# A change to a kernel

A Trainium2 kernel in raw Bass. Each change is traced through the code before it is run; then its result is given, and at the end why.

## The inputs

From the reference program:

~~~python
D_MODEL = 1024
BATCH = 1
SEQ = 512
DEPTH = 2
CONV_CH = D_MODEL // 2
CONV_K = 3
SGU_WIDTH = D_MODEL // 2
SGU_GROUPS = 4
SGU_GROUP_CH = SGU_WIDTH // SGU_GROUPS
CHUNK = 128
ATT_HEADS = 8
HEAD_DIM = 64
ATT_WIDTH = ATT_HEADS * HEAD_DIM
Q_BLOCK = 128
N_BRANCH = 3
D_FF = ((8 * D_MODEL + 3 * 256 - 1) // (3 * 256)) * 256
IN_COLS = 3 * CONV_CH + 2 * SGU_WIDTH + 3 * ATT_WIDTH + N_BRANCH * D_MODEL
EPS = 1e-6
kernel_name = "hybrid_gated_conv_sgu_stickbreaking"
_drawn_inputs = setup_inputs
def setup_inputs(seed: int = 0) -> dict:
    key = jax.random.key(seed)
    ks = jax.random.split(key, 17)
    L, D = DEPTH, D_MODEL
    nrm = lambda k, shape, s: jax.random.normal(k, shape, jnp.float32) * s
    return {
        "x": jax.random.normal(ks[0], (BATCH, SEQ, D), jnp.float32),
        "mix_norm_g": 1.0 + nrm(ks[1], (L, D), 0.02),
        "w_in": nrm(ks[2], (L, D, IN_COLS), D ** -0.5),
        "b_gate": nrm(ks[3], (L, N_BRANCH * D), 0.02),
        "conv_w": nrm(ks[4], (L, CONV_K, CONV_CH), CONV_K ** -0.5),
        "conv_b": nrm(ks[5], (L, CONV_CH), 0.02),
        "sgu_ln_g": 1.0 + nrm(ks[6], (L, SGU_WIDTH), 0.02),
        "sgu_ln_b": nrm(ks[7], (L, SGU_WIDTH), 0.02),
        "sgu_w": nrm(ks[8], (L, SGU_GROUPS, CHUNK, CHUNK), CHUNK ** -0.5),
        "sgu_b": nrm(ks[9], (L, SGU_GROUPS, CHUNK), 0.02),
        "q_norm_g": 1.0 + nrm(ks[10], (L, HEAD_DIM), 0.02),
        "k_norm_g": 1.0 + nrm(ks[11], (L, HEAD_DIM), 0.02),
        "w_branch_out": nrm(ks[12], (L, N_BRANCH, CONV_CH, D), CONV_CH ** -0.5),
        "w_o": nrm(ks[13], (L, D, D), D ** -0.5),
        "ffn_norm_g": 1.0 + nrm(ks[14], (L, D), 0.02),
        "w_gate_up": nrm(ks[15], (L, D, 2 * D_FF), D ** -0.5),
        "w_down": nrm(ks[16], (L, D_FF, D), D_FF ** -0.5),
    }
def setup_inputs(seed=0):
    import zlib
    import numpy as np
    out = dict(_drawn_inputs(seed))
    spreads = {}
    factors = {'b_gate': 7.976,
     'conv_b': 3.722,
     'sgu_ln_g': 8.0,
     'sgu_ln_b': 8.0,
     'sgu_b': 6.004,
     'q_norm_g': 8.0,
     'k_norm_g': 8.0,
     'ffn_norm_g': 2.938}
    for name, (base, spread) in spreads.items():
        noise = np.random.default_rng([zlib.crc32(name.encode()), seed]).standard_normal(out[name].shape)
        drawn = base * np.exp(spread * noise) if base else spread * noise
        out[name] = __import__('jax').numpy.asarray(drawn.astype(out[name].dtype))
    for name, factor in factors.items():
        out[name] = (out[name] * factor).astype(out[name].dtype)
    return out
~~~

## The kernel

This version passes the check below. Parts that the changes do not touch are left out, as marked.

~~~python
from contextlib import ExitStack
import concourse.bass as bass
from concourse import mybir
P = 128
T = 512
NT = T // P
D = 1024
KD = D // P
L = 2
CH = D // 2
KC = CH // P
HD = 64
PAIRS = CH // (2 * HD)
DFF = 2816
KF = DFF // P
PARTS = [(0, 8), (8, 8), (16, 6)]
EPS = 1e-6
MASKED = -1e30
C_B, C_C, C_X, C_U, C_SV, C_Q, C_K, C_V, C_G = [CH * i for i in range(8)] + [8 * CH]
RAW = 4
AHEAD = 3
NB = 4
UP, UA, UM, UO = 10, 8 * 3 + 6, 4 * KD, KD
UF = [2 * n + KD for _, n in PARTS]
B_P, B_A, B_M, B_O = 0, UP, UP + UA, UP + UA + UM
B_F = [B_O + UO, B_O + UO + UF[0], B_O + UO + UF[0] + UF[1]]
UL = B_F[2] + UF[2]
assert UL % RAW == 0
R_GM, R_GF, R_BG, R_CW, R_CB, R_GQ, R_GK, NPAR = 0, 8, 16, 40, 52, 56, 57, 58
Z_BLOCKS = [(0, [0]), (1, [1, 3]), (2, [2])]
Z_AT = {0: 0, 1: 0, 3: 384, 2: 0}
S_AT = {0: 0, 1: 512, 3: 896, 2: 1024}
S_COLS = [(0, 512), (512, 512), (1024, 256)]
M_P, M_PAIR, M_PAIR_LAST = 5, 6, 3
M_LAYER = M_P + (PAIRS - 1) * M_PAIR + M_PAIR_LAST + 1
CHAINS = 2 + 2 * PAIRS
F32 = mybir.dt.float32
F32R = mybir.dt.float32r
ALU = mybir.AluOpType
ACT = mybir.ActivationFunctionType
class Units:
    def __init__(self, quad, off=0):
        self.quad, self.off = quad, off
    def count(self, c, credit=0):
        return self.quad * 4 + (self.off + c + 1 + credit)
    def round(self, c, step=1):
        return self.quad * step + ((self.off + c) // 4 + 1) * step
    def slot(self, c):
        return (self.off + c) % 4
def places(l):
    q = UL // 4
    return {
        "P": Units(l * q),
        "A": lambda j: Units(l * q + (B_A // 4) + j * 2, B_A % 4),
        "M": lambda m: Units(l * q + B_M // 4 + m),
        "O": lambda i: Units(l * q + B_O // 4 + i),
        "GU": lambda p, i: Units(l * q + B_F[p] // 4 + i),
        "WD": lambda p, i: Units(l * q + (B_F[p] + 2 * PARTS[p][1]) // 4 + i),
    }
def build(nc, x, mix_norm_g, w_in, b_gate, conv_w, conv_b, sgu_ln_g, sgu_ln_b, sgu_w, sgu_b,
          q_norm_g, k_norm_g, w_branch_out, w_o, ffn_norm_g, w_gate_up, w_down, out):
    ctx = ExitStack()
    with ctx:
        plan = [(nc.sbuf_base + 31) // 32 * 32]
        def sb(name, shape, dt=F32, at=None):
            size = 4
            for n in shape[1:]:
                size *= n
            if at is None:
                at = plan[0]
                plan[0] += (size + 31) // 32 * 32
            t = nc.alloc_sbuf_tensor_at(name, shape, dt, offset=at)
            offsets[name] = at
            return t
        offsets = {}
        def sem(name):
            return ctx.enter_context(nc.semaphore(name))
        xT = sb("xT", [P, KD, T])
        xg_hi = sb("xg_hi", [P, KD, T], F32R)
        xg_lo = sb("xg_lo", [P, KD, T], F32R)
        raw = [sb(f"raw{i}", [P, KD, P]) for i in range(RAW)]
        w_lo = [sb(f"w_lo{i}", [P, KD, P], F32R, at=offsets[f"raw{i}"]) for i in range(RAW)]
        w_hi = [sb(f"w_hi{i}", [P, KD, P], F32R) for i in range(RAW)]
        ident = sb("ident", [P, P])
        ones = sb("ones", [P, P])
        head_ones = sb("head_ones", [P, P])
        ident_r = sb("ident_r", [P, P], F32R)
        neg_tri = sb("neg_tri", [P, P], F32R)
        neg_ones = sb("neg_ones", [P, P], F32R)
# ... lines 90 to 97 left out
        gain0 = sb("gain0", [P, KD])
        ln_stats = sb("ln_stats", [P, NT, 6])
        ln_mv = sb("ln_mv", [P, NT, 2])
# ... lines 101 to 103 left out
        ln_rstd = sb("ln_rstd", [P, NT])
# ... lines 105 to 110 left out
        v_tok = sb("v_tok", [P, NT, CH], at=offsets["yc_hi"])
        ln_g = sb("ln_g", [P, CH], at=offsets["yc_lo"])
        ln_b = sb("ln_b", [P, CH], at=offsets["yc_lo"] + 4 * CH)
        sw_raw = sb("sw_raw", [P, KC, P], at=offsets["yc_lo"] + 8 * CH)
        gates = sb("gates", [P, KD, T])
        toks = gates[:, :, :].rearrange("p a b -> p (a b)").rearrange("p (n d) -> p n d", n=NT)
        S0 = sb("S0", [P, T])
        S1 = sb("S1", [P, T])
        S2 = sb("S2", [P, T])
        QT = sb("QT", [P, T])
        KT = sb("KT", [P, T])
        conv_in = sb("conv_in", [P, 2 + T])
        N0 = sb("N0", [P, T])
        N1 = sb("N1", [P, T])
# ... lines 125 to 142 left out
        bank = [ctx.enter_context(nc.psum_tensor(f"bank{i}", [P, T], F32)) for i in range(NB)]
        z = [ctx.enter_context(nc.psum_tensor(f"z{i}", [P, T], F32)) for i in range(3)]
        misc = ctx.enter_context(nc.psum_tensor("misc", [P, T], F32))
        bank_yb, bank_sq = z[0], z[1]
        sv_bank = [z[0], z[2], z[1]]
        raw_full = [sem(f"raw_full{i}") for i in range(RAW)]
        hi_done = sem("hi_done")
        lo_done = sem("lo_done")
        unit_done = sem("unit_done")
        bank_free = [sem(f"bank_free{i}") for i in range(NB)]
        passed = sem("passed")
        consts = sem("consts")
        ident_ok = sem("ident_ok")
        x_in = sem("x_in")
        par_in = sem("par_in")
        ln_in = sem("ln_in")
        sw_in = sem("sw_in")
        sw_masked = sem("sw_masked")
        par_ok = sem("par_ok")
        x_turned = sem("x_turned")
        x_new = sem("x_new")
        xg_hi_ok = sem("xg_hi_ok")
        xg_ok = sem("xg_ok")
# ... lines 166 to 169 left out
        misc_done = sem("misc_done")
        misc_free = sem("misc_free")
        sv_raw = sem("sv_raw")
        sv_ok = sem("sv_ok")
        sv_turned = sem("sv_turned")
        ln_var = sem("ln_var")
        ln_chain = sem("ln_chain")
        ln_pre = sem("ln_pre")
        ln_hi = sem("ln_hi")
# ... lines 179 to 182 left out
        qk_sq = sem("qk_sq")
# ... lines 184 to 215 left out
        act_pre = sem("act_pre")
        mid_hi_ok = sem("mid_hi_ok")
        mid_ok = sem("mid_ok")
        o_turned = sem("o_turned")
        o_act = sem("o_act")
        o_dve = sem("o_dve")
        stored = sem("stored")
        block = ctx.enter_context(nc.Block())
        @block.sync
        def _(sp):
            def cols(w, l, c0, r0=0, kc=KD):
                return w[l].rearrange("(c p) n -> p c n", p=P)[:, r0:r0 + kc, bass.ds(c0, P)]
            def load(at, c, src, kc=KD):
                sp.wait_ge(unit_done, at.count(c))
                sp.dma_start(raw[at.slot(c)][:, 0:kc, :], src).then_inc(raw_full[at.slot(c)], 16)
            sp.dma_start(toks, x.rearrange("b (n p) d -> p (b n) d", p=P)).then_inc(x_in, 16)
            sp.dma_start(par_rows[0:KD, :], mix_norm_g[0].rearrange("(a p) -> a p", p=P)).then_inc(x_in, 16)
            with sp.Fori(0, L) as l:
                pl = places(l)
                order = [C_SV, C_SV + P, C_SV + 2 * P, C_SV + 3 * P, C_Q, C_K] + [C_G + P * m for m in range(4, 8)]
                for c, c0 in enumerate(order):
                    load(pl["P"], c, cols(w_in, l, c0))
                    if c == 0:
                        sp.wait_ge(par_ok, l + 1)
                        sp.sem_inc(passed, 1)
                        rows = [(mix_norm_g[1 - l], R_GM, 8), (ffn_norm_g[l], R_GF, 8),
                                (b_gate[l], R_BG, 24), (conv_b[l], R_CB, 4)]
                        for src, r, n in rows:
                            sp.dma_start(par_rows[r:r + n, :], src.rearrange("(a p) -> a p", p=P)).then_inc(par_in, 16)
                        sp.dma_start(par_rows[R_CW:R_CW + 12, :],
                                     conv_w[l].rearrange("k (a p) -> (k a) p", p=P)).then_inc(par_in, 16)
                        for src, r in ((q_norm_g, R_GQ), (k_norm_g, R_GK)):
                            for h in range(2):
                                sp.dma_start(par_rows[r:r + 1, h * HD:(h + 1) * HD],
                                             src[l].rearrange("(a p) -> a p", a=1)).then_inc(par_in, 16)
                    if c == 1:
                        sp.dma_start(ln_g[:, :], sgu_ln_g[l].partition_broadcast(P)).then_inc(ln_in, 16)
                        sp.dma_start(ln_b[:, :], sgu_ln_b[l].partition_broadcast(P)).then_inc(ln_in, 16)
                        sp.dma_start(sgu_bias[:, :, :].rearrange("p g t -> p (g t)"),
                                     sgu_b[l].rearrange("g t -> (g t)").partition_broadcast(P)).then_inc(ln_in, 16)
                        sp.dma_start(sw_raw[:, :, :], sgu_w[l].rearrange("g t s -> t g s")).then_inc(sw_in, 16)
                def attention_loads(j, last):
                    at = pl["A"](j)
                    order = [C_V + P * j]
                    if not last:
                        order += [C_Q + P * (j + 1), C_K + P * (j + 1)]
                    order += [C_B + P * j, C_C + P * j, C_X + P * j, C_U + P * j, C_G + P * j]
                    for c, c0 in enumerate(order):
                        load(at, c, cols(w_in, l, c0))
# ... lines 265 to 295 left out
        def _(pool):
            def triangle(t, keep, fill, base, mult, step):
                nc.gpsimd.affine_select(out=t, in_=t, compare_op=keep, fill=fill, base=base,
                                        pattern=[[step, P]], channel_multiplier=mult)
            nc.gpsimd.memset(ident[:, :], 0.0)
            nc.gpsimd.memset(S0[:, 0:P], -1.0)
            nc.gpsimd.memset(S1[:, 0:P], 0.0)
            pool.drain()
            triangle(ident[:, :], ALU.not_equal, 1.0, 0, 1, -1)
            triangle(S0[:, 0:P], ALU.is_ge, 0.0, 0, 1, -1)
            triangle(S1[:, 0:P], ALU.is_gt, MASKED, 0, -1, 1)
            pool.drain()
            nc.gpsimd.memset(ones[:, :], 1.0).then_inc(ident_ok, 1)
            def square_sum(nth, c):
                pool.wait_ge(x_new, nth + 1)
                dst = sq_sum if c == 0 else sq_one
                nc.gpsimd.tensor_tensor(dst, xT[:, c, :], xT[:, c, :], ALU.mult)
                pool.drain()
                if c:
                    add = nc.gpsimd.tensor_tensor(sq_sum, sq_sum, sq_one, ALU.add)
                    if c == KD - 1:
                        add.then_inc(sq_ok, 1)
                    pool.drain()
            def head_square(nth, src, n_misc=None):
                pool.wait_ge(qk_raw, nth)
                if n_misc is not None:
                    pool.wait_ge(misc_done, n_misc)
                    pool.sem_inc(passed, 1)
                nc.gpsimd.tensor_tensor(S2[:, :], src[:, :], src[:, :], ALU.mult).then_inc(qk_sq, 1)
            for c in range(KD):
                square_sum(c, c)
            with pool.Fori(0, L) as l:
                pool.wait_ge(sw_in, l * 16 + 16)
                pool.sem_inc(passed, 1)
                for g in range(KC):
                    last = nc.gpsimd.affine_select(
                        out=sw_raw[:, g, :], in_=sw_raw[:, g, :], compare_op=ALU.is_ge, fill=0.0,
                        base=0, pattern=[[-1, P]], channel_multiplier=1)
                last.then_inc(sw_masked, 1)
                m0 = l * M_LAYER + 1
                head_square(l * 8 + 1, QT)
                head_square(l * 8 + 2, KT, m0 + 3)
                with pool.Fori(0, PAIRS - 1) as j:
                    m = m0 + j * M_PAIR + M_P
                    head_square(l * 8 + (j * 2 + 3), QT)
                    head_square(l * 8 + (j * 2 + 4), KT, m + 2)
                for half in range(2):
                    for c in range(KD):
                        square_sum(l * (2 * KD) + (KD * (half + 1) + c), c)
        @block.tensor
        def _(pe):
            mm = nc.tensor.matmul
            def unit(at, c, his, los, dsts=None, kc=KD, k0=0, ready=None):
                wh, wl = w_hi[at.slot(c)], w_lo[at.slot(c)]
                dsts = dsts or [bank[at.slot(c)]]
                per = kc // len(dsts)
                def w_hi_passes(k):
                    if ready:
                        pe.wait_ge(ready[0], ready[1] + (k + 1))
                    dst = dsts[k // per]
                    mm(dst[:, :], wh[:, k0 + k, :], his[k], start=(k % per == 0), stop=False)
                    mm(dst[:, :], wh[:, k0 + k, :], los[k], start=False, stop=False)
                def w_lo_pass(k):
                    return mm(dsts[k // per][:, :], wl[:, k0 + k, :], his[k], start=False, stop=(k % per == per - 1))
                pe.wait_ge(bank_free[at.slot(c)], at.round(c))
                pe.wait_ge(hi_done, at.count(c))
                late = 1 if ready else 0
                for k in range(kc - late):
                    w_hi_passes(k)
                pe.wait_ge(lo_done, at.count(c))
                for k in range(kc - late):
                    last = w_lo_pass(k)
                if late:
                    w_hi_passes(kc - 1)
                    last = w_lo_pass(kc - 1)
                last.then_inc(unit_done, 1)
            xh = [xg_hi[:, k, :] for k in range(KD)]
            xl = [xg_lo[:, k, :] for k in range(KD)]
            def turn(dst, src):
                for n in range(4):
                    last = nc.tensor.transpose(dst[:, n * P:(n + 1) * P], src(n), ident[:, :])
                return last
            def four_transposes(n_misc, src, what, value):
                pe.wait_ge(what, value)
                pe.wait_ge(misc_free, n_misc + 1)
                turn(misc, src).then_inc(misc_done, 1)
# ... lines 382 to 395 left out
            def cumulate(h3):
                pe.wait_ge(sp_lo, h3 + 3)
                for g, blocks in Z_BLOCKS:
                    for i in blocks:
                        for i2 in range(i, NT):
                            width = T - P * i2
                            at = Z_AT[i] + P * (i2 - i)
                            w = neg_tri if i2 == i else neg_ones
                            for s in (s_hi, s_lo):
                                last = mm(z[g][:, at:at + width], w[:, :], s[:, S_AT[i2]:S_AT[i2] + width],
                                          start=False, stop=(i2 == NT - 1), skip_group_check=True)
                    last.then_inc(cum_done, 1)
            def attend(h3, n_misc, v_count):
                pe.wait_ge(a_lo, h3 + 3)
                pe.wait_ge(v_ok, v_count)
                pe.wait_ge(misc_free, n_misc + 1)
                for i in range(NT):
                    width = T - P * i
                    dst = misc[:, P * i:T]
                    a = slice(S_AT[i], S_AT[i] + width)
                    mm(dst, v_hi[:, i, :], s_hi[:, a], start=(i == 0), stop=False, skip_group_check=True)
                    mm(dst, v_hi[:, i, :], s_lo[:, a], start=False, stop=False, skip_group_check=True)
                    last = mm(dst, v_lo[:, i, :], s_hi[:, a], start=False, stop=(i == NT - 1), skip_group_check=True)
                last.then_inc(misc_done, 1)
            def head_squares(n_misc, nth):
                pe.wait_ge(qk_sq, nth)
                pe.wait_ge(misc_free, n_misc + 1)
                mm(misc[:, :], head_ones[:, :], S2[:, :], start=True, stop=True).then_inc(misc_done, 1)
            def row_squares(nth):
                pe.wait_ge(sq_ok, nth)
                mm(bank_sq[:, :], ones[:, :], sq_sum, start=True, stop=True).then_inc(sq_done, 1)
            def mix(n_misc, j, n_slab):
                pe.wait_ge(slab_in, n_slab)
                pe.wait_ge(misc_free, n_misc + 1)
                for n in range(NT):
                    dst = misc[:, n * P:(n + 1) * P]
                    wh = sw_hi[:, bass.ds(j, 1), :].rearrange("p a t -> p (a t)")
                    wl = sw_lo[:, bass.ds(j, 1), :].rearrange("p a t -> p (a t)")
                    mm(dst, mix_hi[:, n, :], wh, start=True, stop=False)
                    mm(dst, mix_hi[:, n, :], wl, start=False, stop=False)
                    last = mm(dst, mix_lo[:, n, :], wh, start=False, stop=True)
                last.then_inc(misc_done, 1)
            pe.wait_ge(x_in, 32)
            pe.wait_ge(ident_ok, 1)
            nc.tensor.transpose(misc[:, 0:KD], par_rows[0:KD, :], ident[0:KD, 0:KD]).then_inc(misc_done, 1)
            for c in range(KD):
                if c >= NB:
                    pe.wait_ge(x_new, c - NB + 1)
                for n in range(NT):
                    last = nc.tensor.transpose(bank[c % NB][:, n * P:(n + 1) * P], toks[:, n, c * P:(c + 1) * P],
                                               ident[:, :])
                last.then_inc(x_turned, 1)
            pe.wait_ge(x_new, KD)
            pe.wait_ge(consts, 1)
            with pe.Fori(0, L) as l:
                pl = places(l)
# ... lines 452 to 457 left out
                pe.wait_ge(par_in, l * (9 * 16) + 9 * 16)
                pe.wait_ge(misc_free, m0 + 1)
                pe.sem_inc(passed, 1)
                nc.tensor.transpose(misc[:, 0:NPAR], par_rows[0:NPAR, :], ident[0:NPAR, 0:NPAR]).then_inc(misc_done, 1)
                unit(at, 3, xh, xl)
                unit(at, 4, xh, xl)
# ... lines 464 to 537 left out
                with pe.Fori(0, 2) as i:
                    for c in range(4):
                        unit(pl["O"](i), c, mh, ml, ready=(mid_ok, mids) if c == 0 else None)
                def gate_up(p, i, first=False):
                    at = pl["GU"](p, i)
                    for c in range(4):
                        unit(at, c, xh, xl, ready=(xg_ok, l * (2 * KD) + KD) if first and c == 0 else None)
                        if first and c == 1:
                            row_squares(l * 2 + 2)
# ... lines 547 to 552 left out
                        for c in range(4):
                            unit(pl["WD"](p, i), c, mh[:n], ml[:n], kc=n, k0=KD - n,
                                 ready=(mid_ok, mids + (KD + f0)) if c == 0 else None)
            pe.wait_ge(x_new, KD + 2 * KD * L)
            for n in range(NT):
                for half in range(2):
                    b = 2 * n + half
                    if b >= NB:
                        pe.wait_ge((o_act, o_dve)[half], n - 1)
                    for c in range(4):
                        last = nc.tensor.transpose(bank[b % NB][:, c * P:(c + 1) * P],
                                                   xT[:, 4 * half + c, n * P:(n + 1) * P], ident[:, :])
                    last.then_inc(o_turned, 1)
        @block.scalar
        def _(act):
            af = nc.scalar.activation
            def split_hi(at, c, kc=KD):
                act.wait_ge(raw_full[at.slot(c)], at.round(c, 16))
                af(w_hi[at.slot(c)][:, 0:kc, :], raw[at.slot(c)][:, 0:kc, :], ACT.Copy).then_inc(hi_done, 1)
            def rms_chain(nth, src, count, freed=None):
                act.wait_ge(chain_done, nth + 1)
                op = af(N0[:, :], src[:, :], ACT.Identity, scale=1.0 / count, bias=eps[:, 0:1])
                if freed is not None:
                    op.then_inc(freed, 1)
                act.drain()
                af(N1[:, :], N0[:, :], ACT.Ln)
                act.drain()
                af(N1[:, :], N1[:, :], ACT.Exp, scale=-0.5)
                act.drain()
                af(N2, N1[:, :], ACT.Square).then_inc(chain, 1)
            def xg_round(n_new, c, gain):
                act.wait_ge(x_new, n_new)
                af(xg_hi[:, c, :], xT[:, c, :], ACT.Copy, scale=gain).then_inc(xg_hi_ok, 1)
            def ln_exp_table():
                act.preload_act_table_set("natural_log_exp_and_others")
            def softplus_logs(h3):
                for g, (a, n) in enumerate(S_COLS):
                    act.wait_ge(z_done, h3 + (g + 1))
                    af(t_s[:, a:a + n], z[g][:, 0:n], ACT.Abs)
                act.drain()
                for g, (a, n) in enumerate(S_COLS):
                    af(t_s[:, a:a + n], t_s[:, a:a + n], ACT.Exp, scale=-1.0)
                act.drain()
                for g, (a, n) in enumerate(S_COLS):
                    af(t_s[:, a:a + n], t_s[:, a:a + n], ACT.Ln, bias=1.0).then_inc(z_ln, 1)
            def softplus_hi(h3):
                for g, (a, n) in enumerate(S_COLS):
                    act.wait_ge(sp_ok, h3 + (g + 1))
                    af(s_hi[:, a:a + n], t_s[:, a:a + n], ACT.Copy).then_inc(sp_hi, 1)
            def attention_exp(h3):
                for g, (a, n) in enumerate(S_COLS):
                    act.wait_ge(cum_done, h3 + (g + 1))
                    af(t_s[:, a:a + n], z[g][:, 0:n], ACT.Exp).then_inc(a_exp, 1)
                act.drain()
                for g, (a, n) in enumerate(S_COLS):
                    af(s_hi[:, a:a + n], t_s[:, a:a + n], ACT.Copy).then_inc(a_hi, 1)
            def yc_round(n_misc, j, e):
                rows = slice(HD * e, HD * e + HD)
                act.wait_ge(misc_done, n_misc + 1)
                af(yc_hi[rows, bass.ds(j, 1), :].rearrange("p a t -> p (a t)"), misc[rows, :], ACT.Copy).then_inc(yc_hi_ok, 1)
            def ln_round(l, n):
                act.wait_ge(ln_pre, l * NT + n + 1)
                af(yb_hi[:, :, n * P:(n + 1) * P], (S0, S1)[n % 2][:, :].rearrange("p (g c) -> p g c", g=KC),
                   ACT.Copy).then_inc(ln_hi, 1)
            act.wait_ge(consts, 1)
            start = Units(0)
            for c in range(AHEAD):
                split_hi(start, c)
            act.wait_ge(par_ok, 1)
            for c in range(KD):
                xg_round(c + 1, c, gain0[:, c:c + 1])
            with act.Fori(0, L) as l:
                pl = places(l)
                m0 = l * M_LAYER + 1
# ... lines 627 to 636 left out
                    if c >= 2:
                        split_hi(at, 3 + c)
                split_hi(at, 7)
                split_hi(at, 8)
                ln_exp_table()
                act.wait_ge(ln_var, l + 1)
                af(ln_v[:, :], ln_mv[:, :, 1:2].rearrange("p n a -> p (n a)"), ACT.Identity, bias=eps[:, 0:1])
                act.drain()
# ... lines 645 to 648 left out
                af(ln_t[:, :], ln_r[:, :], ACT.Square).then_inc(ln_chain, 1)
                act.wait_ge(misc_done, m0 + 3)
                rms_chain(nchain + 1, misc, HD, misc_free)
                split_hi(at, 9)
                act.wait_ge(qk_nrm, l * 8 + 1)
                af(q_hi[:, :], QT[:, :], ACT.Copy).then_inc(qk_hi, 1)
                act.wait_ge(misc_done, m0 + 4)
                rms_chain(nchain + 2, misc, HD, misc_free)
                ln_round(l, 0)
# ... lines 658 to 672 left out
                    def flat(t):
                        return t[:, bass.ds(j, 1), :].rearrange("p a t -> p (a t)")
                    def mix_slabs():
                        act.wait_ge(ln_ok, l * 4 + 4)
                        act.wait_ge(misc_done, m0 - 1)
                        for dst, src in ((mix_hi, yb_hi), (mix_lo, yb_lo)):
                            act.dma_start(dst[:, :, :].bitcast(F32),
                                          src[:, bass.ds(j, 1), :].rearrange("p a (n c) -> p (a n) c", n=NT).bitcast(F32)
                                          ).then_inc(slab_in, 16)
                    def ya_round():
                        act.wait_ge(ya_pre, pairs + 1)
                        af(flat(ya_hi), S1[:, :], ACT.Copy).then_inc(ya_hi_ok, 1)
                    def gelu_u():
                        act.wait_ge(u_raw, pairs + 1)
                        af(S2[:, :], S2[:, :], ACT.Gelu).then_inc(u_ok, 1)
                    def yb_round():
                        act.wait_ge(yb_pre, pairs + 1)
                        act.sem_inc(passed, 1)
                        af(flat(yb_hi), N0[:, :], ACT.Copy).then_inc(yb_hi_ok, 1)
# ... lines 692 to 746 left out
                    def sigmoid(s, gate, bias):
                        af(s[:, :], gate, ACT.Sigmoid, bias=par[:, bass.ds(m + (R_BG + bias * KD), 1)]).then_inc(g_sig, 1)
# ... lines 749 to 803 left out
                                xg_round(l * (2 * KD) + (i * 4 + (2 * KD + c + 1)), bass.ds(i * 4 + c, 1),
                                         par[:, bass.ds(i * 4 + (R_GM + c), 1)])
            for n in range(NT):
                act.wait_ge(o_turned, 2 * n + 1)
                af(toks[:, n, 0:T], bank[(2 * n) % NB][:, :], ACT.Copy).then_inc(o_act, 1)
        @block.vector
        def _(dve):
            tt, ts, stt = nc.vector.tensor_tensor, nc.vector.tensor_scalar, nc.vector.scalar_tensor_tensor
            copy = nc.vector.tensor_copy
            def split_lo(at, c, kc=KD):
                dve.wait_ge(hi_done, at.count(c))
                r, h, w = raw[at.slot(c)], w_hi[at.slot(c)], w_lo[at.slot(c)]
                tt(w[:, 0:kc, :], r[:, 0:kc, :], h[:, 0:kc, :].bitcast(F32), ALU.subtract).then_inc(lo_done, 1)
            def scaled(at, c, dst):
                dve.wait_ge(unit_done, at.count(c, RAW))
                return tt(dst, bank[at.slot(c)][:, :], rstd[:, :], ALU.mult).then_inc(bank_free[at.slot(c)], 1)
            def newton(nth, dst):
                dve.wait_ge(chain, nth + 1)
                stt(N2, N0[:, :], -0.5, N2, ALU.mult, ALU.mult)
                dve.drain()
                stt(dst, N2, 1.5, N1[:, :], ALU.add, ALU.mult).then_inc(chain_done, 1)
                dve.drain()
            def xg_rest(n_hi, c, gain):
                dve.wait_ge(xg_hi_ok, n_hi)
                stt(xg_lo[:, c, :], xT[:, c, :], gain, xg_hi[:, c, :].bitcast(F32), ALU.mult, ALU.subtract
                    ).then_inc(xg_ok, 1)
            def softplus_sum(h3):
                for g, (a, n) in enumerate(S_COLS):
                    dve.wait_ge(z_ln, h3 + (g + 1))
                    stt(t_s[:, a:a + n], z[g][:, 0:n], 0.0, t_s[:, a:a + n], ALU.max, ALU.add).then_inc(sp_ok, 1)
            def softplus_lo(h3):
                for g, (a, n) in enumerate(S_COLS):
                    dve.wait_ge(sp_hi, h3 + (g + 1))
                    tt(s_lo[:, a:a + n], t_s[:, a:a + n], s_hi[:, a:a + n].bitcast(F32), ALU.subtract).then_inc(sp_lo, 1)
            def attention_lo(h3):
                for g, (a, n) in enumerate(S_COLS):
                    dve.wait_ge(a_hi, h3 + (g + 1))
                    tt(s_lo[:, a:a + n], t_s[:, a:a + n], s_hi[:, a:a + n].bitcast(F32), ALU.subtract).then_inc(a_lo, 1)
            def yc_rest(nth, j, e):
                rows = slice(HD * e, HD * e + HD)
                dve.wait_ge(yc_hi_ok, nth + 1)
                flat = lambda t: t[rows, bass.ds(j, 1), :].rearrange("p a t -> p (a t)")
                tt(flat(yc_lo), misc[rows, :], flat(yc_hi).bitcast(F32), ALU.subtract).then_inc(yc_ok, 1)
                dve.drain()
                dve.sem_inc(misc_free, 1)
            def head_norm(nth_chain, s, gain):
                newton(nth_chain, N1[:, :])
                stt(s[:, :], s[:, :], gain, N1[:, :], ALU.mult, ALU.mult).then_inc(qk_nrm, 1)
            def head_rest(s, hi, lo, n_qk):
                dve.wait_ge(qk_hi, n_qk)
                tt(lo[:, :], s[:, :], hi[:, :].bitcast(F32), ALU.subtract).then_inc(qk_ok, 1)
            dve.sem_inc(unit_done, RAW)
            dve.sem_inc(a_exp, 3)
            dve.sem_inc(merged, 1)
            for s in (chain_done, misc_free, yb_bank_free):
                dve.sem_inc(s, 1)
            nc.vector.memset(eps[:, :], EPS)
            nc.vector.memset(conv_in[:, 0:2], 0.0)
            nc.vector.memset(head_ones[:, :], 0.0)
            nc.vector.memset(N0[:, 0:P], -1.0)
            dve.drain()
            nc.vector.memset(head_ones[0:HD, 0:HD], 1.0)
            nc.vector.memset(head_ones[HD:P, HD:P], 1.0)
            dve.wait_ge(ident_ok, 1)
            copy(ident_r[:, :], ident[:, :])
            copy(neg_tri[:, :], S0[:, 0:P])
            copy(mask_add[:, :], S1[:, 0:P])
            copy(neg_ones[:, :], N0[:, 0:P])
            dve.drain()
            dve.sem_inc(consts, 1)
            dve.wait_ge(misc_done, 1)
            copy(gain0[:, :], misc[:, 0:KD]).then_inc(par_ok, 1)
            dve.drain()
            dve.sem_inc(misc_free, 1)
            for c in range(KD):
                dve.wait_ge(x_turned, c + 1)
                copy(xT[:, c, :], bank[c % NB][:, :]).then_inc(x_new, 1)
                if c >= 1:
                    xg_rest(c, c - 1, gain0[:, c - 1:c])
            xg_rest(KD, KD - 1, gain0[:, KD - 1:KD])
            for b in range(NB):
                dve.sem_inc(bank_free[b], 1)
            start = Units(0)
            for c in range(AHEAD):
                split_lo(start, c)
            with dve.Fori(0, L) as l:
# ... lines 890 to 893 left out
                def layer_norm(n):
                    e = (S0, S1)[n % 2]
                    if n >= 2:
                        dve.drain()
                    ts(e[:, :], v_tok[:, n, :], ln_mv[:, n, 0:1], ln_rstd[:, n:n + 1], ALU.subtract, ALU.mult)
                    dve.drain()
                    tt(e[:, :], e[:, :], ln_g[:, :], ALU.mult)
                    dve.drain()
                    tt(e[:, :], e[:, :], ln_b[:, :], ALU.add).then_inc(ln_pre, 1)
                def layer_norm_lo(n):
                    dve.wait_ge(ln_hi, l * 4 + n + 1)
                    tt(yb_lo[:, :, n * P:(n + 1) * P], (S0, S1)[n % 2][:, :].rearrange("p (g c) -> p g c", g=KC),
                       yb_hi[:, :, n * P:(n + 1) * P].bitcast(F32), ALU.subtract).then_inc(ln_ok, 1)
                def keep_tokens(c, src):
                    return copy(v_tok[:, :, c * P:(c + 1) * P], src[:, :].rearrange("p (n c) -> p n c", n=NT))
                split_lo(at, 3)
                split_lo(at, 4)
                newton(nchain, rstd[:, :])
                for c in range(4):
# ... lines 913 to 915 left out
                    if c >= 2:
                        split_lo(at, c + 3)
                dve.wait_ge(misc_done, m0 + 1)
                copy(par[:, 0:NPAR], misc[:, 0:NPAR])
                dve.drain()
# ... lines 921 to 925 left out
                dve.drain()
                dve.sem_inc(qk_raw, 1)
                split_lo(at, 7)
                for c in range(3):
                    dve.wait_ge(sv_turned, l * 3 + c + 1)
                    keep_tokens(c, sv_bank[c])
                scaled(at, 5, KT[:, :])
                dve.drain()
                dve.sem_inc(qk_raw, 1)
                dve.wait_ge(misc_done, m0 + 2)
                keep_tokens(3, misc)
                dve.drain()
                dve.sem_inc(misc_free, 1)
                for n in range(NT):
                    nc.vector.bn_stats(ln_stats[:, n, :], v_tok[:, n, :])
                dve.drain()
# ... lines 942 to 983 left out
                    def flat(t):
                        return t[:, j1, :].rearrange("p a t -> p (a t)")
                    def tap(k):
                        return par[:, bass.ds(j + (R_CW + 4 * k), 1)]
                    def convolution():
                        dve.drain()
                        tt(conv_in[:, 2:2 + T], S1[:, :], S2[:, :], ALU.mult)
                        dve.drain()
                        ts(S1[:, :], conv_in[:, 2:2 + T], tap(2), par[:, bass.ds(j + R_CB, 1)], ALU.mult, ALU.add)
                        dve.drain()
                        stt(S1[:, :], conv_in[:, 1:1 + T], tap(1), S1[:, :], ALU.mult, ALU.add)
                        dve.drain()
                        stt(S1[:, :], conv_in[:, 0:T], tap(0), S1[:, :], ALU.mult, ALU.add)
                        dve.drain()
                        tt(S1[:, :], S1[:, :], S0[:, :], ALU.mult).then_inc(ya_pre, 1)
                    def ya_rest():
                        dve.wait_ge(ya_hi_ok, pairs + 1)
                        tt(flat(ya_lo), S1[:, :], flat(ya_hi).bitcast(F32), ALU.subtract).then_inc(ya_ok, 1)
                    def yb_rest():
                        dve.wait_ge(yb_hi_ok, pairs + 1)
                        tt(flat(yb_lo), N0[:, :], flat(yb_hi).bitcast(F32), ALU.subtract).then_inc(yb_ok, 1)
                    def v_rest():
                        dve.wait_ge(v_hi_ok, pairs + 1)
                        tt(v_lo[:, :, :], misc[:, :].rearrange("p (n c) -> p n c", n=NT), v_hi[:, :, :].bitcast(F32),
                           ALU.subtract).then_inc(v_ok, 1)
                        dve.drain()
                        dve.sem_inc(misc_free, 1)
# ... lines 1011 to 1077 left out
                def mixed(n_misc, j1):
                    dve.wait_ge(misc_done, n_misc + 1)
                    b = sgu_bias[:, j1, :].broadcast_to([P, NT, P])
                    tt(N0[:, :].rearrange("p (n t) -> p n t", n=NT), misc[:, :].rearrange("p (n t) -> p n t", n=NT),
                       b, ALU.add).then_inc(misc_free, 1)
                def with_u(pairs):
                    dve.drain()
                    dve.wait_ge(u_ok, pairs + 1)
                    tt(N0[:, :], N0[:, :], S2[:, :], ALU.mult).then_inc(yb_pre, 1)
# ... lines 1087 to 1129 left out
                def renew(at, c, i, prep, gain_row=0, news=0):
                    dve.wait_ge(unit_done, at.count(c, RAW))
                    xc = bass.ds(i * 4 + c, 1)
                    xs = xT[:, xc, :].rearrange("p a t -> p (a t)")
                    tt(xs, xs, bank[at.slot(c)][:, :], ALU.add).then_inc(bank_free[at.slot(c)], 1)
                    if prep:
                        dve.drain()
                        dve.sem_inc(x_new, 1)
                        dve.wait_ge(xg_hi_ok, news + (i * 4 + (c + 1)))
                        stt(xg_lo[:, xc, :].rearrange("p a t -> p (a t)"), xs, par[:, bass.ds(i * 4 + (gain_row + c), 1)],
                            xg_hi[:, xc, :].rearrange("p a t -> p (a t)").bitcast(F32), ALU.mult, ALU.subtract
                            ).then_inc(xg_ok, 1)
# ... lines 1142 to 1180 left out
                            renew(at, c, i, p == len(PARTS) - 1, R_GM, l * (2 * KD) + 2 * KD)
                            split_lo(at, c + 3)
            for n in range(NT):
                dve.wait_ge(o_turned, 2 * n + 2)
                copy(toks[:, n, T:2 * T], bank[(2 * n + 1) % NB][:, :]).then_inc(o_dve, 1)
def kernel(**inputs):
    import numpy as np
    import concourse.bacc as bacc
    from concourse.bass_utils import run_bass_kernel_spmd
    names = ["x", "mix_norm_g", "w_in", "b_gate", "conv_w", "conv_b", "sgu_ln_g", "sgu_ln_b", "sgu_w", "sgu_b",
             "q_norm_g", "k_norm_g", "w_branch_out", "w_o", "ffn_norm_g", "w_gate_up", "w_down"]
    nc = bacc.Bacc("TRN2", target_bir_lowering=False, num_devices=1)
    arrays, args = {}, []
    for name in names:
        a = np.ascontiguousarray(inputs[name])
        arrays[f"in_{name}"] = a
        args.append(nc.dram_tensor(f"in_{name}", a.shape, mybir.dt.from_np(a.dtype), kind="ExternalInput").ap())
    out = nc.dram_tensor("out_x", (1, T, D), F32, kind="ExternalOutput").ap()
    build(nc, *args, out)
    got = run_bass_kernel_spmd(nc, [arrays], core_ids=[0])
    return got.results[0]["out_x"]
~~~

## The check

Each version is built for the chip and then run in the instruction-level simulator with its race detector on. The run must end, and the outputs must be finite and agree with the reference within bounds. A version can fail by a data race, a semaphore race, a deadlock, NaN or inf, wrong values, a read of memory that it has not written, or a refusal by the build. The simulator fills memory that was never written with NaN and refuses most reads of bytes that still belong to an earlier tile. The race detector takes semaphore waits and drains, with what follows from them, as order. Queue order serves between TensorE's matmuls and transposes, except in the row-tile case below; on another engine it does not order a compute instruction's write after an earlier compute instruction's read, whatever the distance. It also counts as data races, when nothing orders them, two engines on one PSUM bank and 32-partition quadrant, reads included; two matmuls from different row tiles of one tiling mode into one bank and quadrant; and two Pool instructions in which different Q7 cores both read or both write the same 16 partitions, the cores being counted from each operand's start partition. A wait on an engine's compute instruction covers its earlier compute instructions. Most reads of SBUF or PSUM bytes last written under another tensor's name are refused, padding included.

## Change 1, to the kernel above

~~~diff
--- before.py
+++ after.py
@@ -83,7 +83,7 @@
         w_hi = [sb(f"w_hi{i}", [P, KD, P], F32R) for i in range(RAW)]
         ident = sb("ident", [P, P])
         ones = sb("ones", [P, P])
-        head_ones = sb("head_ones", [P, P])
+        head_ones = sb("head_ones", [P, P], F32R)
         ident_r = sb("ident_r", [P, P], F32R)
         neg_tri = sb("neg_tri", [P, P], F32R)
         neg_ones = sb("neg_ones", [P, P], F32R)
@@ -117,6 +117,8 @@
         S0 = sb("S0", [P, T])
         S1 = sb("S1", [P, T])
         S2 = sb("S2", [P, T])
+        sq_hi = sb("sq_hi", [P, T], F32R)
+        sq_lo = sb("sq_lo", [P, T], F32R, at=offsets["S2"])
         QT = sb("QT", [P, T])
         KT = sb("KT", [P, T])
         conv_in = sb("conv_in", [P, 2 + T])
@@ -145,6 +147,7 @@
         misc = ctx.enter_context(nc.psum_tensor("misc", [P, T], F32))
         bank_yb, bank_sq = z[0], z[1]
         sv_bank = [z[0], z[2], z[1]]
+        out_bank = [[*z, misc], bank]
         raw_full = [sem(f"raw_full{i}") for i in range(RAW)]
         hi_done = sem("hi_done")
         lo_done = sem("lo_done")
@@ -172,6 +175,7 @@
         sv_raw = sem("sv_raw")
         sv_ok = sem("sv_ok")
         sv_turned = sem("sv_turned")
+        sv_kept = sem("sv_kept")
         ln_var = sem("ln_var")
         ln_chain = sem("ln_chain")
         ln_pre = sem("ln_pre")
@@ -216,7 +220,8 @@
         act_pre = sem("act_pre")
         mid_hi_ok = sem("mid_hi_ok")
         mid_ok = sem("mid_ok")
-        o_turned = sem("o_turned")
+        o_turned0 = sem("o_turned0")
+        o_turned1 = sem("o_turned1")
         o_act = sem("o_act")
         o_dve = sem("o_dve")
         stored = sem("stored")
@@ -228,14 +233,17 @@
             def load(at, c, src, kc=KD):
                 sp.wait_ge(unit_done, at.count(c))
                 sp.dma_start(raw[at.slot(c)][:, 0:kc, :], src).then_inc(raw_full[at.slot(c)], 16)
-            sp.dma_start(toks, x.rearrange("b (n p) d -> p (b n) d", p=P)).then_inc(x_in, 16)
             sp.dma_start(par_rows[0:KD, :], mix_norm_g[0].rearrange("(a p) -> a p", p=P)).then_inc(x_in, 16)
+            x_toks = x.rearrange("b (n p) d -> p (b n) d", p=P)
+            for half in range(2):
+                cut = slice(half * D // 2, (half + 1) * D // 2)
+                sp.dma_start(toks[:, :, cut], x_toks[:, :, cut]).then_inc(x_in, 16)
             with sp.Fori(0, L) as l:
                 pl = places(l)
                 order = [C_SV, C_SV + P, C_SV + 2 * P, C_SV + 3 * P, C_Q, C_K] + [C_G + P * m for m in range(4, 8)]
                 for c, c0 in enumerate(order):
                     load(pl["P"], c, cols(w_in, l, c0))
-                    if c == 0:
+                    if c == 3:
                         sp.wait_ge(par_ok, l + 1)
                         sp.sem_inc(passed, 1)
                         rows = [(mix_norm_g[1 - l], R_GM, 8), (ffn_norm_g[l], R_GF, 8),
@@ -248,7 +256,7 @@
                             for h in range(2):
                                 sp.dma_start(par_rows[r:r + 1, h * HD:(h + 1) * HD],
                                              src[l].rearrange("(a p) -> a p", a=1)).then_inc(par_in, 16)
-                    if c == 1:
+                    if c == 4:
                         sp.dma_start(ln_g[:, :], sgu_ln_g[l].partition_broadcast(P)).then_inc(ln_in, 16)
                         sp.dma_start(ln_b[:, :], sgu_ln_b[l].partition_broadcast(P)).then_inc(ln_in, 16)
                         sp.dma_start(sgu_bias[:, :, :].rearrange("p g t -> p (g t)"),
@@ -321,7 +329,12 @@
                 if n_misc is not None:
                     pool.wait_ge(misc_done, n_misc)
                     pool.sem_inc(passed, 1)
-                nc.gpsimd.tensor_tensor(S2[:, :], src[:, :], src[:, :], ALU.mult).then_inc(qk_sq, 1)
+                nc.gpsimd.tensor_tensor(S2[:, :], src[:, :], src[:, :], ALU.mult)
+                nc.gpsimd.tensor_tensor(sq_hi[:, :], src[:, :], src[:, :], ALU.mult)
+                pool.drain()
+                nc.gpsimd.tensor_tensor(sq_lo[:, :], S2[:, :], sq_hi[:, :].bitcast(F32), ALU.subtract
+                                        ).then_inc(qk_sq, 1)
+            pool.wait_ge(consts, 1)
             for c in range(KD):
                 square_sum(c, c)
             with pool.Fori(0, L) as l:
@@ -420,7 +433,8 @@
             def head_squares(n_misc, nth):
                 pe.wait_ge(qk_sq, nth)
                 pe.wait_ge(misc_free, n_misc + 1)
-                mm(misc[:, :], head_ones[:, :], S2[:, :], start=True, stop=True).then_inc(misc_done, 1)
+                mm(misc[:, :], head_ones[:, :], sq_hi[:, :], start=True, stop=False)
+                mm(misc[:, :], head_ones[:, :], sq_lo[:, :], start=False, stop=True).then_inc(misc_done, 1)
             def row_squares(nth):
                 pe.wait_ge(sq_ok, nth)
                 mm(bank_sq[:, :], ones[:, :], sq_sum, start=True, stop=True).then_inc(sq_done, 1)
@@ -439,13 +453,14 @@
             pe.wait_ge(ident_ok, 1)
             nc.tensor.transpose(misc[:, 0:KD], par_rows[0:KD, :], ident[0:KD, 0:KD]).then_inc(misc_done, 1)
             for c in range(KD):
+                if c == KD // 2:
+                    pe.wait_ge(x_in, 48)
                 if c >= NB:
-                    pe.wait_ge(x_new, c - NB + 1)
+                    pe.wait_ge(xg_ok, c - NB + 1)
                 for n in range(NT):
                     last = nc.tensor.transpose(bank[c % NB][:, n * P:(n + 1) * P], toks[:, n, c * P:(c + 1) * P],
                                                ident[:, :])
                 last.then_inc(x_turned, 1)
-            pe.wait_ge(x_new, KD)
             pe.wait_ge(consts, 1)
             with pe.Fori(0, L) as l:
                 pl = places(l)
@@ -553,16 +568,13 @@
                         for c in range(4):
                             unit(pl["WD"](p, i), c, mh[:n], ml[:n], kc=n, k0=KD - n,
                                  ready=(mid_ok, mids + (KD + f0)) if c == 0 else None)
-            pe.wait_ge(x_new, KD + 2 * KD * L)
-            for n in range(NT):
-                for half in range(2):
-                    b = 2 * n + half
-                    if b >= NB:
-                        pe.wait_ge((o_act, o_dve)[half], n - 1)
+            for half in range(2):
+                pe.wait_ge(x_new, KD + 2 * KD * L - KD // 2 * (1 - half))
+                for n in range(NT):
                     for c in range(4):
-                        last = nc.tensor.transpose(bank[b % NB][:, c * P:(c + 1) * P],
+                        last = nc.tensor.transpose(out_bank[half][n][:, c * P:(c + 1) * P],
                                                    xT[:, 4 * half + c, n * P:(n + 1) * P], ident[:, :])
-                    last.then_inc(o_turned, 1)
+                    last.then_inc((o_turned0, o_turned1)[half], 1)
         @block.scalar
         def _(act):
             af = nc.scalar.activation
@@ -616,11 +628,13 @@
                    ACT.Copy).then_inc(ln_hi, 1)
             act.wait_ge(consts, 1)
             start = Units(0)
-            for c in range(AHEAD):
-                split_hi(start, c)
             act.wait_ge(par_ok, 1)
             for c in range(KD):
-                xg_round(c + 1, c, gain0[:, c:c + 1])
+                act.wait_ge(x_turned, c + 1)
+                af(xg_hi[:, c, :], bank[c % NB][:, :], ACT.Copy, scale=gain0[:, c:c + 1]).then_inc(xg_hi_ok, 1)
+                af(xT[:, c, :], bank[c % NB][:, :], ACT.Copy).then_inc(x_new, 1)
+                if c >= KD - AHEAD:
+                    split_hi(start, c - KD + AHEAD)
             with act.Fori(0, L) as l:
                 pl = places(l)
                 m0 = l * M_LAYER + 1
@@ -637,7 +651,17 @@
                     if c >= 2:
                         split_hi(at, 3 + c)
                 split_hi(at, 7)
+                def keep_tokens(c, src):
+                    return af(v_tok[:, :, c * P:(c + 1) * P], src[:, :].rearrange("p (n c) -> p n c", n=NT),
+                              ACT.Copy)
+                for c in range(3):
+                    act.wait_ge(sv_turned, l * 3 + c + 1)
+                    keep_tokens(c, sv_bank[c]).then_inc(sv_kept, 1)
                 split_hi(at, 8)
+                act.wait_ge(misc_done, m0 + 2)
+                keep_tokens(3, misc).then_inc(sv_kept, 1)
+                act.drain()
+                act.sem_inc(misc_free, 1)
                 ln_exp_table()
                 act.wait_ge(ln_var, l + 1)
                 af(ln_v[:, :], ln_mv[:, :, 1:2].rearrange("p n a -> p (n a)"), ACT.Identity, bias=eps[:, 0:1])
@@ -804,8 +828,8 @@
                                 xg_round(l * (2 * KD) + (i * 4 + (2 * KD + c + 1)), bass.ds(i * 4 + c, 1),
                                          par[:, bass.ds(i * 4 + (R_GM + c), 1)])
             for n in range(NT):
-                act.wait_ge(o_turned, 2 * n + 1)
-                af(toks[:, n, 0:T], bank[(2 * n) % NB][:, :], ACT.Copy).then_inc(o_act, 1)
+                act.wait_ge(o_turned0, n + 1)
+                af(toks[:, n, 0:T], out_bank[0][n][:, :], ACT.Copy).then_inc(o_act, 1)
         @block.vector
         def _(dve):
             tt, ts, stt = nc.vector.tensor_tensor, nc.vector.tensor_scalar, nc.vector.scalar_tensor_tensor
@@ -823,10 +847,6 @@
                 dve.drain()
                 stt(dst, N2, 1.5, N1[:, :], ALU.add, ALU.mult).then_inc(chain_done, 1)
                 dve.drain()
-            def xg_rest(n_hi, c, gain):
-                dve.wait_ge(xg_hi_ok, n_hi)
-                stt(xg_lo[:, c, :], xT[:, c, :], gain, xg_hi[:, c, :].bitcast(F32), ALU.mult, ALU.subtract
-                    ).then_inc(xg_ok, 1)
             def softplus_sum(h3):
                 for g, (a, n) in enumerate(S_COLS):
                     dve.wait_ge(z_ln, h3 + (g + 1))
@@ -859,16 +879,18 @@
                 dve.sem_inc(s, 1)
             nc.vector.memset(eps[:, :], EPS)
             nc.vector.memset(conv_in[:, 0:2], 0.0)
-            nc.vector.memset(head_ones[:, :], 0.0)
+            nc.vector.memset(N1[:, 0:P], 0.0)
             nc.vector.memset(N0[:, 0:P], -1.0)
             dve.drain()
-            nc.vector.memset(head_ones[0:HD, 0:HD], 1.0)
-            nc.vector.memset(head_ones[HD:P, HD:P], 1.0)
+            nc.vector.memset(N1[0:HD, 0:HD], 1.0)
+            nc.vector.memset(N1[HD:P, HD:P], 1.0)
             dve.wait_ge(ident_ok, 1)
             copy(ident_r[:, :], ident[:, :])
             copy(neg_tri[:, :], S0[:, 0:P])
             copy(mask_add[:, :], S1[:, 0:P])
             copy(neg_ones[:, :], N0[:, 0:P])
+            dve.drain()
+            copy(head_ones[:, :], N1[:, 0:P])
             dve.drain()
             dve.sem_inc(consts, 1)
             dve.wait_ge(misc_done, 1)
@@ -876,11 +898,10 @@
             dve.drain()
             dve.sem_inc(misc_free, 1)
             for c in range(KD):
-                dve.wait_ge(x_turned, c + 1)
-                copy(xT[:, c, :], bank[c % NB][:, :]).then_inc(x_new, 1)
-                if c >= 1:
-                    xg_rest(c, c - 1, gain0[:, c - 1:c])
-            xg_rest(KD, KD - 1, gain0[:, KD - 1:KD])
+                dve.wait_ge(x_new, c + 1)
+                stt(xg_lo[:, c, :], bank[c % NB][:, :], gain0[:, c:c + 1], xg_hi[:, c, :].bitcast(F32),
+                    ALU.mult, ALU.subtract).then_inc(xg_ok, 1)
+            dve.drain()
             for b in range(NB):
                 dve.sem_inc(bank_free[b], 1)
             start = Units(0)
@@ -895,17 +916,13 @@
                     e = (S0, S1)[n % 2]
                     if n >= 2:
                         dve.drain()
-                    ts(e[:, :], v_tok[:, n, :], ln_mv[:, n, 0:1], ln_rstd[:, n:n + 1], ALU.subtract, ALU.mult)
+                    stt(e[:, :], v_tok[:, n, :], ln_mv[:, n, 0:1], ln_g[:, :], ALU.subtract, ALU.mult)
                     dve.drain()
-                    tt(e[:, :], e[:, :], ln_g[:, :], ALU.mult)
-                    dve.drain()
-                    tt(e[:, :], e[:, :], ln_b[:, :], ALU.add).then_inc(ln_pre, 1)
+                    stt(e[:, :], e[:, :], ln_rstd[:, n:n + 1], ln_b[:, :], ALU.mult, ALU.add).then_inc(ln_pre, 1)
                 def layer_norm_lo(n):
                     dve.wait_ge(ln_hi, l * 4 + n + 1)
                     tt(yb_lo[:, :, n * P:(n + 1) * P], (S0, S1)[n % 2][:, :].rearrange("p (g c) -> p g c", g=KC),
                        yb_hi[:, :, n * P:(n + 1) * P].bitcast(F32), ALU.subtract).then_inc(ln_ok, 1)
-                def keep_tokens(c, src):
-                    return copy(v_tok[:, :, c * P:(c + 1) * P], src[:, :].rearrange("p (n c) -> p n c", n=NT))
                 split_lo(at, 3)
                 split_lo(at, 4)
                 newton(nchain, rstd[:, :])
@@ -926,16 +943,10 @@
                 dve.drain()
                 dve.sem_inc(qk_raw, 1)
                 split_lo(at, 7)
-                for c in range(3):
-                    dve.wait_ge(sv_turned, l * 3 + c + 1)
-                    keep_tokens(c, sv_bank[c])
                 scaled(at, 5, KT[:, :])
                 dve.drain()
                 dve.sem_inc(qk_raw, 1)
-                dve.wait_ge(misc_done, m0 + 2)
-                keep_tokens(3, misc)
-                dve.drain()
-                dve.sem_inc(misc_free, 1)
+                dve.wait_ge(sv_kept, l * 4 + 4)
                 for n in range(NT):
                     nc.vector.bn_stats(ln_stats[:, n, :], v_tok[:, n, :])
                 dve.drain()
@@ -1181,8 +1192,8 @@
                             renew(at, c, i, p == len(PARTS) - 1, R_GM, l * (2 * KD) + 2 * KD)
                             split_lo(at, c + 3)
             for n in range(NT):
-                dve.wait_ge(o_turned, 2 * n + 2)
-                copy(toks[:, n, T:2 * T], bank[(2 * n + 1) % NB][:, :]).then_inc(o_dve, 1)
+                dve.wait_ge(o_turned1, n + 1)
+                copy(toks[:, n, T:2 * T], out_bank[1][n][:, :]).then_inc(o_dve, 1)
 def kernel(**inputs):
     import numpy as np
     import concourse.bacc as bacc
~~~

### Trace

1. Hunks in order.
 - `head_ones` becomes F32R. New `sq_hi` (2 KiB); `sq_lo` lies on S2's bytes.
 - `out_bank = [[*z, misc], bank]`. New semaphores `sv_kept`, `o_turned0`, `o_turned1`; `o_turned` goes.
 - SP start: the `par_rows` load goes first and `toks` is loaded in two column halves, all three on `x_in`.
 - Layer parameter loads move from c==0 to c==3, and the LN and SGU loads from c==1 to c==4.
 - Pool `head_square`: three operations with one drain. Pool also waits `consts`.
 - PE: two matmuls in `head_squares`; start-up waits `x_in` 32, then 48 at c==4, and `xg_ok` replaces `x_new`. The output transposes are reordered.
 - ACT: start-up produces `xg_hi` and `xT`; ACT also does `keep_tokens` and reads `out_bank[0]`.
 - DVE: `xg_rest` goes, `head_ones` is built through N1, start-up `xg_lo` reads PSUM, LayerNorm is two `stt`, the statistics wait `sv_kept`, and the output reads `out_bank[1]`.

2. `head_ones` and N1. N1[:, 0:P] is zeroed, drained, set to 1 on two 64-row blocks, then after the four copies a `dve.drain()` precedes `copy(head_ones[:, :], N1[:, 0:P])`. Another drain precedes `consts`. ACT, a later writer of N1, waits `consts`. Ones are exact in F32R, and both matmul operands are F32R and legal.

3. `sq_hi` and `sq_lo`. Is any byte read under the wrong name? S2 is written as S2, `sq_hi` is written, the drain follows, then `sq_lo` is written while S2 is read as S2. PE reads `sq_lo` under its own name after `qk_sq`. The printed gelu path concerns later S2 contents, and its writer lies in left-out lines. Overwriting `sq_hi` for K: Pool waits `misc_done` m0+3, which is Q's `head_squares` (parameters m0+1, fourth SV turn m0+2, Q m0+3), and the increment sits on the second matmul. All operands start at partition 0, so no Pool core crosses another's partitions. The reuse of `sq_hi` for the next pair follows `qk_raw` from partly left-out lines; those cannot be followed here. Growth is 2 KiB and the total cannot be formed.

4. Start-up banks. c=0: PE fills bank 0, ACT reads it twice and raises `x_new` to 1, DVE waits 1, reads it and raises `xg_ok` to 1. c=4: PE waits `xg_ok` >= 1 before refilling bank 0. c=7: it waits 4 for bank 3. ACT and DVE never overlap in a bank, since DVE's wait on `x_new` covers both ACT reads. The removed PE waits on `x_new` are replaced: units need `bank_free`, raised after DVE's eight `stt` and a drain. `gain0` is ordered for ACT by `par_ok`. ACT's eight `x_new` increments precede any DVE one, because DVE waited for 8.

5. SP moves. `load` at c=3 for layer 0 needs `unit_done` >= 4, given by `dve.sem_inc(unit_done, RAW)`, so the parameter loads are issued without unit 0. PE needs `par_in` only before unit 3. At c=4 the load needs unit 0 done, and PE reaches unit 0 without the LN data. No cycle appears in the printed lines.

6. `x_in`. SP issues `par_rows[0:KD, :]`, then `toks` half 0, then `toks` half 1, each `.then_inc(x_in, 16)`, with no wait between them. The total is 48. PE does `pe.wait_ge(x_in, 32)`, transposes `par_rows[0:KD]`, then `toks` columns 0 to 511 for c=0..3, and only at c==4 waits 48. Which increments can make 32? Parameters 16 + half 0 16 is the intended pair. Parameters 16 + half 1 16 also gives 32, as does a partial mixture: parameters 16, half 0 at 8, half 1 at 8. Before the change there were two DMAs and the wait of 32 was the full total, so it could only mean both.

7. Does the issue order on SP close it? The Trainium skill's DMA page states that completion is not FIFO per issuing engine, and that two DMAs in flight sharing one semaphore let an intermediate count be filled by the later DMA's early engine completions. `par_rows[0:KD]` has 8 partitions in its slow dimension, so it uses at most 8 engines while the sequencer posts the rest at once; each half spreads over more. Thus 32 may be met while half 0, or even `par_rows`, is incomplete. Nothing on PE before c=0 rescues it: `ident_ok` is a Pool constant and concerns no DMA. c==4's 48 is the full total and sound, but comes after the early reads. The wait of 32 is therefore ambiguous, and the reads of `par_rows` and `toks` behind it are not ordered after their DMAs.

8. ACT `keep_tokens`. ACT waits `sv_turned` 1..3 and reads z[0], z[2], z[1], then `misc_done` m0+2, drains and raises `misc_free`. That increment comes after DVE's parameter increment, because PE's fourth turn had to see it. DVE's statistics wait `sv_kept` l*4+4, with 4 increments per layer, giving 4 and 8. The PE lines issuing the turns are left out.

9. LayerNorm: (v - mean)*g, drain, then *rstd + b equals the old formula; each `stt` has two tensor inputs in SBUF starting at partition 0.

10. Output. `x_new` ends at 8+32=40; half 0 waits 36, the last `renew` of i=0, which completes xT 0..3. The transposes go into z0, z1, z2, misc, one bank per n, with no refill. Half 1 waits 40, after every DVE read of `bank`. ACT reads `toks` targets n after `o_turned0` n+1, DVE after `o_turned1` n+1. Increment totals of `o_act` and `o_dve` stay at 4. This part closes.

11. Weighing: the flaw of steps 6 and 7 is met at the very start, on the first PE wait, on every run, whether or not the data happens to land in issue order. With the race detector on, the first complaint expected is the wait of 32 that different DMA increments can meet; the unordered reads of `toks` are its consequence. The remaining doubt is whether the detector treats DMAs issued by one engine as ordered in completion; the Trainium skill's statement says they are not. The forecast is a semaphore race.

Verdict before the run: it fails with a semaphore race (chance of passing: 20 in 100).

### Result

The version failed with a semaphore race.

~~~text
SemaphoreRace: PE (I-1134) waits for semaphore $114 x_in >= 32, which can be met by SP (I-122) (incremented it to 16), SP (I-123) (incremented it to 32) and also by SP (I-123) (incremented it to 32), SP (I-124) (incremented it to 48): on hardware the wait may pass after either.
~~~

## Trying a fix

Steps 6 and 7 found it: PE's first x_in >= 32 is met by I-122 with I-123 (`par_rows` and `toks` half 0), or by I-123 rising to 32 before I-124 reaches 48. Half 1 needs its own semaphore, so that 32 is again a full total and the c == 4 wait names one DMA.

~~~diff
--- before.py
+++ after.py
@@ -158,4 +158,5 @@
         ident_ok = sem("ident_ok")
         x_in = sem("x_in")
+        x_in1 = sem("x_in1")
         par_in = sem("par_in")
         ln_in = sem("ln_in")
@@ -238,5 +239,5 @@
             for half in range(2):
                 cut = slice(half * D // 2, (half + 1) * D // 2)
-                sp.dma_start(toks[:, :, cut], x_toks[:, :, cut]).then_inc(x_in, 16)
+                sp.dma_start(toks[:, :, cut], x_toks[:, :, cut]).then_inc((x_in, x_in1)[half], 16)
             with sp.Fori(0, L) as l:
                 pl = places(l)
@@ -455,5 +456,5 @@
             for c in range(KD):
                 if c == KD // 2:
-                    pe.wait_ge(x_in, 48)
+                    pe.wait_ge(x_in1, 16)
                 if c >= NB:
                     pe.wait_ge(xg_ok, c - NB + 1)
~~~

With 16 from `par_rows` and 16 from half 0, x_in ends at 32, and x_in1 ends at 16 from half 1 alone, so neither wait can pass early. The early split into columns stays. One semaphore is added and no memory. The remaining risk is a fault hidden behind the first wait: the moved `keep_tokens`, the `sq_hi` reuse or the new output banks, whose neighbouring lines are partly left out. A pass is more likely than not. Chance of passing: 77 in 100.

The patched version passed the check.

The pass confirms that one semaphore for half 1 closes the race: `x_in` 32 and `x_in1` 16 are now full totals. It cures the fault, adds no order beyond what the reads need and gives up nothing of the change.

The first try's "or by I-123 rising to 32 before I-124 reaches 48" misreads the message: the second way is the increments of I-123 and I-124 together, without I-122. The moved `keep_tokens` and the `sq_hi` reuse, which rest partly on left-out lines, passed in the simulator but were not tested alone; the patched version was not run on a chip.

## Why change 1 failed

The Trainium skill's DMA page gives the rule: completion is not FIFO per issuing engine, and DMAs in flight on one semaphore can fill each other's count. A wait below the total of what is in flight therefore names no particular DMA.

Before the change two DMAs made the full 32, so the wait had one meaning. By the skill's account a chip could read stale `par_rows` or `toks`; this was not run.

The trace in hindsight. Steps 6 and 7 decided it and hold. Step 6 lists parameters plus half 1 and a partial mixture, but not the two halves alone; step 7 covers that pair with "or even `par_rows`, is incomplete".

Step 10 is false in "ACT reads `toks` targets n after `o_turned0` n+1": ACT writes `toks[:, n, 0:T]` there and reads `out_bank[0][n]`. DVE likewise writes `toks[:, n, T:2 * T]` and reads `out_bank[1][n]`.

Steps 3, 5 and 8 leaned on left-out lines and said so. The result settles the doubt of step 11: the detector does not take DMAs of one engine as completing in order. The patched version's pass supports the remaining hunks in the simulator.

To carry over. When a load is split or a DMA is added to a shared semaphore, recount the total: a wait below it, with all the DMAs in flight, no longer says which of them landed.
